# A change to a kernel

A Trainium2 kernel in Tile for eight cores. Each change is traced through the code before it is run; then its result is given, and at the end why.

## The inputs

From the reference program:

~~~python
D_MODEL = 1024
BATCH = 1
SEQ = 1024
DEPTH = 2
DEC_BATCH = 1
DEC_SEQ = 512
PAST_LEN = 128
N_META = 16
HEAD_DIM = 64
BLOCK = 128
WINDOW = 128
ROPE_THETA = 10000.0
EPS = 1e-6
NEG_INF = -1e30
A_WIDTH = D_MODEL // 2
A_HEADS = A_WIDTH // HEAD_DIM
A_KV_HEADS = A_HEADS // 4
A_GROUP = A_HEADS // A_KV_HEADS
B_WIDTH = D_MODEL - A_WIDTH
B_VDIM = 2 * HEAD_DIM
B_HEADS = B_WIDTH // B_VDIM
MIX_WIDTH = A_WIDTH + B_WIDTH
A_Q = A_HEADS * HEAD_DIM
A_KV = A_KV_HEADS * HEAD_DIM
B_QK = 2 * B_HEADS * HEAD_DIM
IN_SIZES = (A_Q, A_KV, A_KV, A_WIDTH, B_QK, B_QK, B_WIDTH, B_WIDTH)
IN_WIDTH = A_Q + 2 * A_KV + A_WIDTH + 2 * B_QK + 2 * B_WIDTH
kernel_name = 'hymba_style_window_gqa_diff_attn_encoder'
_drawn_inputs = setup_float32
def setup_float32(seed: int = 0) -> dict:
    key = jax.random.key(0)
    ks = jax.random.split(key, 14)
    f32 = jnp.float32
    return {
        'x_prompt': jax.random.normal(ks[0], (BATCH, SEQ, D_MODEL), f32),
        'x_sample': jax.random.normal(ks[1], (DEC_BATCH, DEC_SEQ, D_MODEL), f32),
        'meta_tokens': jax.random.normal(ks[2], (N_META, D_MODEL), f32),
        'w_in': jax.random.normal(ks[3], (DEPTH, D_MODEL, IN_WIDTH), f32) * D_MODEL ** -0.5,
        'w_out': jax.random.normal(ks[4], (DEPTH, MIX_WIDTH, D_MODEL), f32) * MIX_WIDTH ** -0.5,
        'pre_norm_g': 1.0 + 0.02 * jax.random.normal(ks[5], (DEPTH, D_MODEL), f32),
        'post_norm_g': 1.0 + 0.02 * jax.random.normal(ks[6], (DEPTH, D_MODEL), f32),
        'sink_logits': 0.5 * jax.random.normal(ks[7], (DEPTH, A_HEADS), f32),
        'lambda_q1': 0.1 * jax.random.normal(ks[8], (DEPTH, HEAD_DIM), f32),
        'lambda_k1': 0.1 * jax.random.normal(ks[9], (DEPTH, HEAD_DIM), f32),
        'lambda_q2': 0.1 * jax.random.normal(ks[10], (DEPTH, HEAD_DIM), f32),
        'lambda_k2': 0.1 * jax.random.normal(ks[11], (DEPTH, HEAD_DIM), f32),
        'subln_g': 1.0 + 0.02 * jax.random.normal(ks[12], (DEPTH, B_VDIM), f32),
    }
def setup_float32(seed=0):
    import zlib
    import numpy as np
    out = dict(_drawn_inputs(seed))
    spreads = {}
    factors = {}
    for name, (base, spread) in spreads.items():
        noise = np.random.default_rng([zlib.crc32(name.encode()), seed]).standard_normal(out[name].shape)
        drawn = base * np.exp(spread * noise) if base else spread * noise
        out[name] = __import__('jax').numpy.asarray(drawn.astype(out[name].dtype))
    for name, factor in factors.items():
        out[name] = (out[name] * factor).astype(out[name].dtype)
    return out
def setup_inputs():
    return {k: jnp.asarray(v).astype(jnp.bfloat16) for k, v in setup_float32(0).items()}
~~~

## The kernel

This version passes the check below. Parts that the changes do not touch are left out, as marked.

~~~python
import math
from contextlib import ExitStack
import numpy as np
import ml_dtypes
import concourse.bass as bass
from concourse import mybir
from concourse.libnrt import PhysicalAddress, get_dma_mask_from_physical, logical_to_physical_core_id
F32 = mybir.dt.float32
BF = mybir.dt.bfloat16
ALU = mybir.AluOpType
ACTF = mybir.ActivationFunctionType
AX = mybir.AxisListType
# ... lines 13 to 15 left out
T = 196
# ... lines 17 to 62 left out
def emit(tc, ins, outs, tabs, safe, flag):
    tab_d, cst_d, mm_d = tabs
    nc = tc.nc
    V, A, P, G = nc.vector, nc.scalar, nc.tensor, nc.gpsimd
# ... lines 67 to 74 left out
    with tc.sbuf_pool(name="const", bufs=1) as cp, \
# ... lines 76 to 79 left out
        def big(name):
            return pp.tile([128, 2, 512], F32, name=name, tag="big", bufs=2)
        def acc(name, dt=F32):
            return pp.tile([128, 512 if dt == F32 else 1024], dt, name=name, tag="acc", bufs=3)
        def misc(name, dt=F32):
            return pp.tile([128, 512 if dt == F32 else 1024], dt, name=name, tag="misc", bufs=1)
        A.preload_act_table_set(LOADSETS)
        with tc.manual_schedule():
            ends = {}
            def open_gather():
                ends["P"] = wp.tile([128, 8, 1024], BF, name="ea", tag="w_aq")
                ends["S"] = wp.tile([64, 8, 1024], BF, name="eb", tag="w_ag") if safe else wp.tile([128, 4, 1024], BF, name="eb", tag="w_bk")
# ... lines 92 to 169 left out
            W = {}
            def load_w(l, nm):
                off, n = w_specs[nm]
                if nm in ("aq", "ag"):
                    W[nm[1], l] = wp.tile([128, 8, 1024], BF, name=f"w_{nm}{l}", tag=f"w_{nm}")
# ... lines 175 to 196 left out
            if safe:
# ... lines 198 to 202 left out
                V.tensor_scalar(sink8[:], sinkf[:], 8.0, None, ALU.mult)
# ... lines 204 to 211 left out
            def vectors(r0, r1):
                pv = misc(f"pvec{r0}", BF)
# ... lines 214 to 235 left out
            PAs = {s: ap.tile([128, FS[s] // 16 if s == "P" else 4, 3, 128], BF, name=f"PA{s}") for s in "PS"}
            V.tensor_copy(VBs[:, 4:6, 128], vm[:])
            V.tensor_copy(VAs[:, 4:6, 64], vm[:])
            xT, hT, sq = {}, {}, {}
# ... lines 240 to 242 left out
            for s, x, n in (("S", xb, 68), ("P", xa, 128)):
                F = FS[s]
                newT(xT, "xT", s, 0), newT(hT, "hT", s, 0), newT(sq, "sq", s, 0, 1)
                pt = acc(f"ptx{s}", BF)
                ptv = pt[:, 0:8 * F].rearrange("p (c t) -> p c t", t=F)
                for c in range(8):
                    P.transpose(ptv[:, c, :], x[0:n, 128 * c:128 * c + 128], ident[0:n, 0:n])
                g_b = vec[:, 0:8].unsqueeze(2).to_broadcast([128, 8, F])
                A.activation(sq[s][:], ptv, ACTF.Square)
                V.tensor_tensor(hT[s][:], ptv, g_b, ALU.mult)
                V.tensor_copy(xT[s][:], ptv)
            def rsqrt(out, in_, n, nparts=128, tmp=None):
                t = out if tmp is None else tmp
                A.activation(t, in_, ACTF.Ln, bias=epst[0:nparts, 0:1], scale=1.0 / n)
                A.activation(out, t, ACTF.Exp, scale=-0.5)
# ... lines 258 to 261 left out
            def small_vectors():
                vectors(16, 34)
                for l in range(2):
                    V.tensor_scalar(sublns[:, l:l + 1], vec[:, 32 + l:33 + l], 1.0 - lam_init[l], None, ALU.mult)
                lprod = cp.tile([128, 2, 2, 64], F32, name="lprod")
                V.tensor_tensor(lprod[:].rearrange("p a l d -> p a (l d)"), lamv[:, 0::2, :], lamv[:, 1::2, :], ALU.mult)
                lsum = cp.tile([128, 2, 2], F32, name="lsum")
                V.tensor_reduce(lsum[:].rearrange("p a l -> p (a l)"), lprod[:].rearrange("p a l d -> p (a l) d"), AX.X, ALU.add)
                A.activation(lsum[:], lsum[:], ACTF.Exp)
# ... lines 271 to 273 left out
            for l in range(2):
                if l == 0:
                    rstd, cs, rtk, ys = {}, {}, {}, {}
                def prenorm(s, l=l):
                    F = FS[s]
                    pss = misc(f"pss{s}{l}")
# ... lines 280 to 290 left out
                    V.tensor_tensor(c2[:], tab[:, :, T0[s]:T0[s] + F], rstd[s].unsqueeze(1).to_broadcast([128, 2, F]), ALU.mult)
                    cs[s] = c2
                def proj(out, w, n, s):
                    F = FS[s]
                    for k in range(8):
                        for i in range(n):
                            P.matmul(out[:, i * F:(i + 1) * F], w[:, k, 128 * i:128 * i + 128], hT[s][:, k, :],
                                         start=(k == 0 and i == 0), stop=(k == 7), skip_group_check=True)
                    return out[:, 0:n * F].rearrange("p (i t) -> p i t", t=F)
                def rope(src, n, outf, s, name):
                    F = FS[s]
                    raw = dp.tile([128, 4, F], BF, name=name + "raw", tag="raw" + s)
                    A.activation(raw[:, 0:n, :], src, ACTF.Copy)
                    def fin():
                        t1 = dp.tile([128, 4, F], BF, name=name + "t1", tag="t1" + s)
                        t2 = dp.tile([128, 4, F], BF, name=name + "t2", tag="t2" + s)
                        pr = acc(f"{name}rot")
                        prv = pr[:, 0:n * F].rearrange("p (b t) -> p b t", t=F)
                        P.matmul(prv, rot, raw[:, 0:n, :], start=True, stop=True)
                        V.tensor_tensor(t1[:, 0:n, :], raw[:, 0:n, :], cs[s][:, 0, :].unsqueeze(1).to_broadcast([128, n, F]), ALU.mult)
                        V.tensor_tensor(t2[:, 0:n, :], prv, cs[s][:, 1, :].unsqueeze(1).to_broadcast([128, n, F]), ALU.mult)
                        return outf(t1, t2)
                    return fin
                (sndk, sndq, K, ra, rb, sbv, sav, rbv, rav, rvP), cc = opened.pop() if opened else open_collective(l)
                if True:
# ... lines 316 to 323 left out
                    def stage_kv(s):
                        t = proj(big(f"pkv{s}{l}")[:, 0, :], W["kv", l], 2 if s == "S" else 1, s)
                        F = FS[s]
                        def out_ak(t1, t2):
# ... lines 328 to 331 left out
                            if s == "S":
                                avc = dp.tile([128, F], BF, name=f"avc{l}", tag="avc", bufs=1)
                                V.tensor_tensor(avc[:], t[:, 1, :], rstd[s], ALU.mult)
# ... lines 335 to 338 left out
                    def stage_bk(s):
                        t = proj(big(f"pbk{s}{l}")[:, 0, :], W["bk", l], 4, s)
# ... lines 341 to 345 left out
                    def stage_q(s, h):
                        nm = "aq" if h == 0 else "bq"
                        t = proj(big(f"pq{h}{s}{l}")[:, 0, :], W[nm, l], 4, s)
                        def out_q(t1, t2):
                            for e in range(2):
                                r = slice(64 * e, 64 * e + 64)
                                done["q" + str(h), s] = V.tensor_tensor(sndq[s][64 * h:64 * h + 64, e::2, :], t1[r], t2[r], ALU.add)
                            r = slice(64 * h, 64 * h + 64)
                            a2a(Q["AB"[h], s][r], sndq[s][r])
                        return rope(t, 4, out_q, s, f"q{h}{s}{l}")
                    def stage_v(s):
                        t = big(f"pv{s}{l}")
                        F = FS[s]
                        if s == "S":
                            tv = proj(t[:, 0, :], W["bv", l], 4, s)
                        else:
                            for k in range(8):
                                P.matmul(t[:, 1, 0:128], hT[s][:, k, :], W["kv", l][:, k, 128:256], start=(k == 0), stop=(k == 7))
                            for k in range(8):
                                P.matmul(t[:, 0, :], hT[s][:, k, :], W["bv", l][:, k, :], start=(k == 0), stop=(k == 7))
                        def fin():
                            if s == "S":
                                V.tensor_tensor(sbv[:, 0::2, :], tv, rstd[s].unsqueeze(1).to_broadcast([128, 4, F]), ALU.mult)
                                done["v", s] = V.tensor_copy(sbv[:, 1::2, :], sbv[:, 0::2, :])
                                a2a(rbv[:], sbv[:])
                                return
                            sv = sndv[:].rearrange("p (a b) f -> p a b f", b=4)
                            avt = t[:, 1, 0:128].rearrange("p (a d) -> p a d", d=64).unsqueeze(2).to_broadcast([128, 2, 4, 64])
                            A.activation(sv[:, :, :, 129:193], avt, ACTF.Copy, scale=rtk[s])
                            bvt = t[:, 0, :].rearrange("p (a d) -> p a d", d=128)
                            A.activation(sndv[:, 0::2, 0:128], bvt, ACTF.Copy, scale=rtk[s])
                            done["v", s] = V.tensor_copy(sndv[:, 1::2, 0:128], sndv[:, 0::2, 0:128])
# ... lines 378 to 404 stand in the diff
                    def unpack(dst, src, n):
                        V.tensor_copy(dst[:, 0:512].rearrange("p (r t) -> p r t", t=64), src[0:n, :, 0:64])
                        V.tensor_copy(dst[:, 512:640].rearrange("p (r t) -> p r t", t=16), src[0:n, :, 52:68])
                    def unpack_S():
                        unpack(Kx, K["S"], 128)
                        unpack(rax, rav, 64)
                        unpack(rvx, rbv, 128)
                    def operands_S():
                        for j0, n in ((0, 4), (4, 1)):
                            pt = acc(f"pvt{l}{j0}", BF)
                            ptv = pt[:].rearrange("p (c t) -> p c t", t=256)
                            for i in range(n):
                                c = slice(128 * (j0 + i), 128 * (j0 + i) + 128)
                                P.transpose(ptv[:, i, 0:128], rvx[:, c], ident)
                                P.transpose(ptv[:, i, 128:192], rax[:, c], ident[0:64, 0:64])
                            if j0 == 0:
                                A.activation(VBs[:, 0:4, 0:128], ptv[:, :, 0:128], ACTF.Copy)
                                V.tensor_copy(VAs[:, 0:4, 0:64], ptv[:, :, 128:192])
                            else:
                                for i in range(2):
                                    V.tensor_scalar(VBs[:, 4 + i, 0:128], ptv[:, 0, 0:128], vm[:, i:i + 1], None, ALU.mult)
                                    V.tensor_scalar(VAs[:, 4 + i, 0:64], ptv[:, 0, 128:192], vm[:, i:i + 1], None, ALU.mult)
# ... lines 427 to 443 left out
                    def put(s, half, dst0, dst1, src, rl, n):
# ... lines 445 to 447 left out
                        if s == "P":
                            m = V.tensor_tensor(t[:, dst0:dst1, :], src, rlb, ALU.mult)
                        else:
                            V.tensor_tensor(t[:, 2 * dst0:2 * dst1:2, :], src[0:64], rlb[0:64], ALU.mult)
                            m = V.tensor_tensor(t[:, 2 * dst0 + 1:2 * dst1:2, :], src[64:128], rlb[64:128], ALU.mult)
# ... lines 453 to 457 left out
                    def masked(t, h, s, j):
                        nb = NB[s]
                        if h == "A" and j < nb:
# ... lines 461 to 463 left out
                            P.matmul(tw[:, 0::2, :], ident, masks, start=True, stop=False, skip_group_check=True)
                            P.matmul(tw[:, d0:d0 + b1 - b0, :], ksrc(s, j), qsrc("A", s, b0, b1), start=False, stop=True, skip_group_check=True)
# ... lines 466 to 470 left out
                    def meta_scores(out, h, s, b):
                        mk = mmask[:, int(s == "S"), :].unsqueeze(1).to_broadcast([128, 4, 128])
                        P.matmul(out, ident, mk, start=True, stop=False, skip_group_check=True)
                        P.matmul(out, ksrc(s, NB[s]), qsrc(h, s, b, b + 4), start=False, stop=True, skip_group_check=True)
                    def maxima(h, s):
                        nb = NB[s]
                        mx = dp.tile([128, 8, 128], BF, name=f"mx{h}{s}{l}", tag="yn", bufs=1)
                        V.memset(mx[:], -1e30)
                        for j in range(nb + 1):
                            v, b0, b1 = masked(big(f"smx{h}{s}{l}{j}"), h, s, j)
                            V.tensor_tensor(mx[:, b0:b1, :], mx[:, b0:b1, :], v, ALU.max)
                        pt = misc(f"pmx{h}{s}{l}", BF)
                        ptv = pt[:].rearrange("p (c t) -> p c t", t=128)
                        for b in range(nb):
                            P.transpose(ptv[:, b, :], mx[:, b, :], ident)
                        mq = dp.tile([128, 8], F32, name=f"mq{h}{s}{l}", tag="mq")
                        V.tensor_reduce(mq[:, 0:nb], ptv[:, 0:nb, :], AX.X, ALU.max)
                        mb = dp.tile([128, 8], BF, name=f"mb{h}{s}{l}", tag="mb")
                        if h == "A":
                            V.tensor_scalar(mq[:, 0:nb], mq[:, 0:nb], sink8[:, l:l + 1], None, ALU.max)
                        V.tensor_copy(mb[:, 0:nb], mq[:, 0:nb])
                        MB[h, s] = ap.tile([128, 8, 128], BF, name=f"MB{h}{s}{l}", tag="yP")
                        V.tensor_scalar(MB[h, s][:, 0:nb, :], mb[:, 0:nb].unsqueeze(2).to_broadcast([128, nb, 128]), -1.0, None, ALU.mult)
                        if h == "A":
                            esq[s] = dp.tile([128, 8], F32, name=f"esq{s}{l}", tag="esq")
                            A.activation(esq[s][:, 0:nb], mb[:, 0:nb], ACTF.Exp, scale=-SC, bias=sinkf[:, l:l + 1])
                    def submax(out, h, s, b):
                        if safe:
                            P.matmul(out, MB[h, s][:, b, :], ident, start=False, stop=True, skip_group_check=True)
                    def steps_A(s):
                        nb = NB[s]
                        ro = 0 if s == "P" else 8
                        so["A", s] = dp.tile([128 if s == "P" else 64, 8, 64], BF, name=f"soA{s}{l}", tag=f"soA{s}", bufs=1)
# ... lines 504 to 509 left out
                        def mm(b, lhs, rhs, stop):
                            g = b // 4
                            if g not in accs:
                                accs[g] = acc(f"oa{l}{s}{g}")
                            m = P.matmul(av(b), lhs, rhs, start=g not in first, stop=stop, skip_group_check=True)
                            first.setdefault(g, m)
                        def scores(j0):
                            if safe and j0 == 0:
                                maxima("A", s)
                            t = big(f"sa{l}{s}{j0}")
                            for i in range(2):
# ... lines 521 to 524 left out
                                P.matmul(tw[:, 0::2, :], ident, masks, start=True, stop=False, skip_group_check=True)
                                P.matmul(tw[:, d0:d0 + b1 - b0, :], ksrc(s, j), qsrc("A", s, b0, b1), start=False, stop=True, skip_group_check=True)
                                for b in range(b0, b1):
                                    submax(tw[:, d0 + b - b0, :], "A", s, b)
                            A.activation(PA[:, j0:j0 + 2].rearrange("p j d t -> p j (d t)"), t[:, :, 0:384], ACTF.Exp, scale=SC)
                        def outputs(j0):
                            for j in (j0, j0 + 1):
                                for b in range(max(j - 1, 0), min(j + 2, nb)):
                                    mm(b, PA[:, j, b - j + 1, :], vsrc("A", s, j), False)
                        def scores_m():
                            t = big(f"sam{l}{s}")
# ... lines 536 to 542 left out
                            A.activation(PAm[:], t[:, 0:ng, :].rearrange("p a t -> p (a t)"), ACTF.Exp, scale=SC)
                        def outputs_m():
                            for b in range(nb):
                                mm(b, PAm[:, b * 128:(b + 1) * 128], vsrc("A", s, nb), True)
# ... lines 547 to 557 left out
                    def steps_B(s):
# ... lines 559 to 563 left out
                        def scores(j):
                            if safe and j == 0:
                                maxima("B", s)
                            t = big(f"sb{l}{s}{j}")
# ... lines 568 to 575 left out
                            A.activation(pb[:, 0:nb * 128], t[:, 0:nb // 4, :].rearrange("p a t -> p (a t)"), ACTF.Exp, scale=SC)
                            pbs[j] = pb
                        def outputs(j):
                            for b in range(nb):
                                g, i = divmod(b, 3)
                                if j == 0 and i == 0:
                                    accs[g] = acc(f"ob{l}{s}{g}")
                                m = P.matmul(accs[g][:, 129 * i:129 * i + 129], pbs[j][:, 128 * b:128 * b + 128], vsrc("B", s, j),
                                             start=(j == 0 and i == 0), stop=(j == nb), skip_group_check=True)
# ... lines 585 to 588 left out
                                    V.reciprocal(rl, v[:, :, 128])
                                    put(s, "B", 3 * g, 3 * g + n, v[:, :, 0:128], rl, n)
                            if j == nb:
                                send_o(s, "B")
                        return [(lambda j=j: scores(j), lambda j=j: outputs(j)) for j in range(nb + 1)]
                    def pipeline(steps, extra={}):
# ... lines 595 to 602 stand in the diff
                        groups = []
                        esm = es if not safe else dp.tile([16, 4], F32, name="esm", tag="esm")
                        def safe_scores():
                            mxm = dp.tile([128, 4, 16], BF, name="mxm", tag="mxm")
                            V.memset(mxm[:], -1e30)
                            mbm = dp.tile([16, 4], BF, name="mbm", tag="mbm")
                            MBm = dp.tile([16, 4, 128], BF, name="MBm", tag="MBm")
                            for p in range(2):
                                ms = misc(f"ms{p}")
                                col = gi = 0
                                for h, w in (("B", 129), ("A", 65)):
                                    for s in "PS":
# ... lines 615 to 617 left out
                                        for j in (range(NB[s] + 1) if h == "B" else (0, NB[s])):
                                            o = ms[:, col:col + 16]
                                            mk = mmask[:, int(s == "S"), 0:16] if j == NB[s] else masks[:, 0, 112:128] if h == "A" else None
                                            if mk is not None:
                                                P.matmul(o, ident, mk, start=True, stop=False, skip_group_check=True)
                                            P.matmul(o, ksrc(s, j), qm, start=mk is None, stop=True, skip_group_check=True)
                                            if p == 0:
                                                V.tensor_tensor(mxm[:, gi, :], mxm[:, gi, :], o, ALU.max)
                                            else:
                                                P.matmul(o, MBm[:, gi, :], ident[0:16, 0:16], start=False, stop=True, skip_group_check=True)
                                            tl.append((j, col))
                                            col += 16
                                        gi += 1
                                        if p == 1:
                                            groups.append((h, w, s, tl))
                                if p == 0:
                                    pt = acc("pmxm", BF)
                                    ptv = pt[:].rearrange("p (c t) -> p c t", t=128)
                                    for gi in range(4):
                                        P.transpose(ptv[0:16, gi, :], mxm[:, gi, :], ident)
                                    mqm = dp.tile([16, 4], F32, name="mqm", tag="mqm")
                                    V.tensor_reduce(mqm[:], ptv[0:16, 0:4, :], AX.X, ALU.max)
                                    V.tensor_scalar(mqm[:, 2:4], mqm[:, 2:4], sink8[0:16, l:l + 1], None, ALU.max)
                                    V.tensor_copy(mbm[:], mqm[:])
                                    V.tensor_scalar(MBm[:], mbm[:].unsqueeze(2).to_broadcast([16, 4, 128]), -1.0, None, ALU.mult)
                                    A.activation(esm[:], mbm[:], ACTF.Exp, scale=-SC, bias=sinkf[0:16, l:l + 1])
                            A.activation(PQ[:, 0:288], ms[:, 0:288], ACTF.Exp, scale=SC)
                        def scores():
                            if safe:
                                return safe_scores()
                            ms = misc("ms")
                            col = 0
                            for h, w in (("B", 129), ("A", 65)):
                                for s in "PS":
# ... lines 652 to 654 left out
                                    for j in (range(NB[s] + 1) if h == "B" else (0, NB[s])):
                                        P.matmul(ms[:, col:col + 16], ksrc(s, j), qm, start=True, stop=True)
                                        tl.append((j, col))
                                        col += 16
                                    groups.append((h, w, s, tl))
                            A.activation(PQ[:, 0:288], ms[:, 0:288], ACTF.Exp, scale=SC)
                            for c0 in (224, 256):
                                V.tensor_tensor(PQ[:, c0:c0 + 16], PQ[:, c0:c0 + 16], keep[:, 112:128], ALU.mult)
                        def outputs():
                            sma = ap.tile([16, 2, 64], BF, name="sma")
                            smb = ap.tile([16, 2, 128], BF, name="smb")
                            mo = misc("mo")
                            off = 0
                            for gi, (h, w, s, tl) in enumerate(groups):
                                for i, (j, c0) in enumerate(tl):
# ... lines 670 to 672 left out
                            for gi, (h, w, s, tl) in enumerate(groups):
                                rl = rls[0:16, 24 + gi:25 + gi]
                                si = int(s == "S")
                                if h == "B":
                                    V.reciprocal(rl, mo[0:16, off + 128:off + 129])
                                    V.tensor_scalar(smb[:, si, :], mo[0:16, off:off + 128], rl, None, ALU.mult)
                                else:
                                    V.tensor_scalar(rl, mo[0:16, off + 64:off + 65], esm[0:16, gi:gi + 1] if safe else es[0:16, l:l + 1], None, ALU.add)
                                    V.reciprocal(rl, rl)
                                    V.tensor_scalar(sma[:, si, :], mo[0:16, off:off + 64], rl, None, ALU.mult)
# ... lines 683 to 685 left out
                        return [(scores, outputs)]
                    og = {}
                    ow = {}
                    def owner_diff(s):
                        n = FS[s] if (l == 0 or s == "P") else 64
                        b = rb[s]
# ... lines 692 to 698 stand in the diff
                        def fin():
                            V.tensor_reduce(dss[0:n], dsq[0:n], AX.X, ALU.add)
                            rsqrt(dss[0:n], dss[0:n], 128, n)
                            return lambda: V.tensor_tensor(dn[0:n], dd[0:n], dss[0:n].unsqueeze(2).to_broadcast([n, 4, 128]), ALU.mult)
                        return fin
                    def owner_TA(s):
                        n = 128
                        og[s] = dp.tile([128, 8, FS[s]], BF, name=f"og{s}{l}", tag=f"og{s}", bufs=1)
                        pt = misc(f"pta{s}{l}", BF)
                        ptv = pt[:].rearrange("p (c t) -> p c t", t=128)
                        a2 = ra[s][0:n].rearrange("p r d -> p (r d)")
                        for c in range(4):
                            P.transpose(ptv[:, c, 0:n], a2[:, 128 * c:128 * c + 128], ident[0:n, 0:n])
                        return lambda: V.tensor_tensor(og[s][:, 0:4, 0:n], ptv[:, 0:4, 0:n], gate[s][:, 0:4, 0:n], ALU.mult)
                    def owner_TB(s):
                        n = 128
                        pt = misc(f"ptb{s}{l}", BF)
                        ptv = pt[:].rearrange("p (c t) -> p c t", t=128)
                        for c in range(4):
                            P.transpose(ptv[:, c, 0:n], ow[s][0:n, c, :], ident[0:n, 0:n])
                        return lambda: V.scalar_tensor_tensor(og[s][:, 4:8, 0:n], ptv[:, 0:4, 0:n], sublns[:, l:l + 1], gate[s][:, 4:8, 0:n], ALU.mult, ALU.mult)
                    def owner_T(s):
                        n = FS[s] if (l == 0 or s == "P") else 64
                        og[s] = dp.tile([128, 8, FS[s]], BF, name=f"og{s}{l}", tag=f"og{s}", bufs=1)
                        pt = misc(f"pt{s}{l}", BF)
                        ptv = pt[:].rearrange("p (c t) -> p c t", t=128)
                        a2 = ra[s][0:n].rearrange("p r d -> p (r d)")
                        for c in range(4):
                            P.transpose(ptv[:, c, 0:n], a2[:, 128 * c:128 * c + 128], ident[0:n, 0:n])
                        for c in range(4):
                            P.transpose(ptv[:, 4 + c, 0:n], ow[s][0:n, c, :], ident[0:n, 0:n])
                        def fin():
                            V.tensor_tensor(og[s][:, 0:4, 0:n], ptv[:, 0:4, 0:n], gate[s][:, 0:4, 0:n], ALU.mult)
                            V.scalar_tensor_tensor(og[s][:, 4:8, 0:n], ptv[:, 4:8, 0:n], sublns[:, l:l + 1], gate[s][:, 4:8, 0:n], ALU.mult, ALU.mult)
                        return fin
                    class Out:
                        def __init__(self, s, l=l):
# ... lines 736 to 739 left out
                            if s == "S":
                                t = big(f"po{s}{l}")
                                self.banks = [t[:, b, 0:4 * F].rearrange("p (c t) -> p c t", t=F) for b in range(2)]
                            else:
                                self.banks = [acc(f"po{s}{l}{b}")[:].rearrange("p (c t) -> p c t", t=F) for b in range(2)]
                        def mm(self, k0, k1):
                            for k in range(k0, k1):
                                for c in range(8):
                                    P.matmul(self.banks[c // 4][:, c % 4, :], W["out", self.l][:, k, 128 * c:128 * c + 128], og[self.s][:, k, 0:self.F],
                                             start=(k == 0 and c % 4 == 0), stop=(k == 7), skip_group_check=True)
                        def evac(self):
                            for b in range(2):
                                c = slice(4 * b, 4 * b + 4)
                                g0 = 16 + 8 * self.l + 4 * b
                                A.activation(self.sq[:, c, :], self.banks[b], ACTF.Square)
                                V.tensor_tensor(self.pog[:, c, :], self.banks[b], vec[:, g0:g0 + 4].unsqueeze(2).to_broadcast([128, 4, self.F]), ALU.mult)
                        def total(self):
                            s, l, F = self.s, self.l, self.F
                            pso = misc(f"pso{s}{l}")
# ... lines 759 to 763 left out
                            return self.fin
                        def fin(self):
                            s, l, F = self.s, self.l, self.F
                            xo, x1 = xT[s], newT(xT, "xT", s, l + 1)
                            if l == 0:
                                newT(hT, "hT", s, 1), newT(sq, "sq", s, 1, 1)
                            for c in (slice(0, 4), slice(4, 8)):
                                V.tensor_tensor(self.pog[:, c, :], self.pog[:, c, :], self.rs[:].unsqueeze(1).to_broadcast([128, 4, F]), ALU.mult)
                                V.tensor_tensor(x1[:, c, 0:F], self.pog[:, c, :], xo[:, c, 0:F], ALU.add)
                                if l == 0:
                                    A.activation(sq[s][:, c, :], x1[:, c, :], ACTF.Square)
                                    V.tensor_tensor(hT[s][:, c, :], x1[:, c, :], vec[:, 8 + c.start:8 + c.stop].unsqueeze(2).to_broadcast([128, 4, F]), ALU.mult)
                    x1s = {}
                    def to_tokens(dst, s):
                        n = 128 if s == "P" else 64
                        pt = acc("x1t" + s, BF)
                        for c in range(8):
                            P.transpose(pt[0:n, 128 * c:128 * c + 128], xT[s][:, c, 0:n], ident)
                        V.tensor_copy(dst[:], pt[0:n, :])
                    def out1():
                        wo = W["out", 1]
                        ys["P"] = ap.tile([128, 1024], BF, name="yP")
                        t = [acc(f"py{h}") for h in range(2)]
                        def mms(h, k0):
                            for k in range(k0, k0 + 4):
# ... lines 789 to 791 left out
                    def out1b(t, mms, hook):
# ... lines 793 to 798 left out
                        for h in range(2):
                            A.activation(jk[:, 512 * h:512 * h + 512], t[h][:], ACTF.Square, accum_out=yss[:, h:h + 1])
                        V.tensor_tensor(yss[:, 0:1], yss[:, 0:1], yss[:, 1:2], ALU.add)
                        rsqrt(yss[:, 0:1], yss[:, 0:1], 1024)
                        def half(h):
                            c = slice(512 * h, 512 * h + 512)
                            if h == 0:
                                V.scalar_tensor_tensor(yn[:, c], t[h][:], yss[:, 0:1], pgb[:, c], ALU.mult, ALU.mult)
                                A.activation(jk[:, 512:1024], t[1][:], ACTF.Copy, scale=yss[:, 0:1])
                            else:
                                V.tensor_tensor(yn[:, c], jk[:, c], pgb[:, c], ALU.mult)
                            V.tensor_tensor(ys["P"][:, c], yn[:, c], x1s["P"][:, c], ALU.add)
                        return half
                    def run(items):
                        pend = []
                        for it in list(items) + [None] * 3:
                            new = [it() if it else None]
                            pend = [f for f in [g() for g in pend] + new if callable(f)]
                    def k_(f, *a):
                        return lambda: f(*a)
                    def with_loads(f, args, key, *loads):
                        def go():
                            g = f(*args)
                            def h():
                                r = g()
                                for nm in loads:
                                    for d in (load_wout(l) if nm == "out" else load_w(l, nm)):
                                        after(d, done[key])
                                return r
                            return h
                        return go
                    attn = steps_A("S") + steps_B("S")
# ... lines 831 to 876 stand in the diff
                        owner_TB("P")()
                        oS.evac()
                        oS.total()
                        oP.mm(4, 8)
                        oS.fin()
                        oP.evac()
                    else:
                        prenorm("S")
                        run([k_(stage_kv, "S"), k_(stage_bk, "S"), (lambda oP=oP: oP.total()), k_(stage_q, "S", 0), k_(stage_v, "S"), k_(stage_q, "S", 1)])
                        prenorm("P")
                        def q0P():
                            g = stage_q("P", 0)
                            def fin():
                                unpack_S()
                                g()
                            return fin
                        run([k_(stage_kv, "P"), k_(stage_bk, "P"), q0P, with_loads(stage_v, ("P",), ("v", "P"), "ag"), operands_S])
                        last = with_loads(stage_q, ("P", 1), ("q1", "P"), "bg")()
                        def loads1():
                            for d in load_wout(1):
# ... lines 897 to 929 stand in the diff
                        oS.evac()
                        if not safe:
                            check(cc)
                        oS.total()
                        oS.fin()
                        ys["S"] = ap.tile([64, 1024], BF, name="yS", tag="xb")
                        half = pyA(lambda: to_tokens(ys["S"], "S"))
# ... lines 937 to 947 left out
~~~

## The check

Each version is built for the chip and then run in the instruction-level simulator with its race detector on. The run must end, and the outputs must be finite and agree with the reference within bounds. A version can fail by a data race, a semaphore race, a deadlock, NaN or inf, wrong values, a read of memory that it has not written, or a refusal by the build. The simulator fills memory that was never written with NaN and refuses most reads of bytes that still belong to an earlier tile. Tile gives a tile its slot at its first write; tiles of one tag take their slots in the order in which the code first writes them, while other ready work may be reordered; a deadlock over slots is found when the kernel is built. The race detector takes semaphore waits and drains, with what follows from them, as order. Queue order serves between TensorE's matmuls and transposes, except in the row-tile case below; on another engine it does not order a compute instruction's write after an earlier compute instruction's read, whatever the distance. It also counts as data races, when nothing orders them, two engines on one PSUM bank and 32-partition quadrant, reads included; two matmuls from different row tiles of one tiling mode into one bank and quadrant; and two Pool instructions in which different Q7 cores both read or both write the same 16 partitions, the cores being counted from each operand's start partition. A wait on an engine's compute instruction covers its earlier compute instructions. Most reads of SBUF or PSUM bytes last written under another tensor's name are refused, padding included.

## Change 1, to the kernel above

~~~diff
--- before.py
+++ after.py
@@ -378,27 +378,46 @@
                             a2a(rvP[:], sndv[:])
                         return fin
                     gate = {}
-                    def stage_gate(s, h):
+                    def gate_mm(s, h, pool):
                         F = FS[s]
-                        if h == 0:
-                            gate[s] = dp.tile([128, 8, F], BF, name=f"gate{s}{l}", tag=f"gate{s}", bufs=1)
-                        t = proj(big(f"pg{h}{s}{l}")[:, 0, :], W["ag" if h == 0 else "bg", l], 4, s)
+                        box = []
+                        def piece(k0, n):
+                            if not box:
+                                box.append(pool(f"pg{h}{s}{l}"))
+                                if h == 0:
+                                    gate[s] = dp.tile([128, 8, F], BF, name=f"gate{s}{l}", tag=f"gate{s}", bufs=1)
+                            w = W["ag" if h == 0 else "bg", l]
+                            for k in range(k0, k0 + n):
+                                for i in range(4):
+                                    P.matmul(box[0][:, i * F:(i + 1) * F], w[:, k, 128 * i:128 * i + 128], hT[s][:, k, :],
+                                             start=(k == 0 and i == 0), stop=(k == 7), skip_group_check=True)
+                        n = 2 if s == "P" else 4
+                        return [lambda k0=k0: piece(k0, n) for k0 in range(0, 8, n)], box
+                    def gate_fin(s, h, box):
                         F = FS[s]
-                        def fin(split=False):
-                            z = dp.tile([128, 4, F], BF, name=f"z{s}{l}{h}", tag="z" + s)
-                            e = dp.tile([128, 4, F], F32, name=f"e{s}{l}{h}", tag="e" + s, bufs=1)
+                        z = dp.tile([128, 4, F], BF, name=f"z{s}{l}{h}", tag="z" + s)
+                        e = dp.tile([128, 4, F], F32, name=f"e{s}{l}{h}", tag="e" + s, bufs=1)
+                        sg = dp.tile([128, 4, F], BF, name=f"sg{s}{l}{h}", tag="sg" + s)
+                        def f0():
+                            t = box[0][:, 0:4 * F].rearrange("p (i t) -> p i t", t=F)
                             V.tensor_tensor(z[:], t, rstd[s].unsqueeze(1).to_broadcast([128, 4, F]), ALU.mult)
                             V.tensor_scalar(e[:], z[:], -40.0, None, ALU.max)
                             A.activation(e[:], e[:], ACTF.Exp, scale=-1.0)
+                        def f1():
                             A.activation(e[:], e[:], ACTF.Ln, bias=epst[:, 1:2])
-                            sg = dp.tile([128, 4, F], BF, name=f"sg{s}{l}{h}", tag="sg" + s)
-                            def fin1():
-                                A.activation(sg[:], e[:], ACTF.Exp, scale=-1.0)
-                                return fin2
-                            def fin2():
-                                V.tensor_tensor(gate[s][:, 4 * h:4 * h + 4, :], sg[:], z[:], ALU.mult)
-                            return fin1 if split else fin1()
-                        return fin
+                        def f2():
+                            A.activation(sg[:], e[:], ACTF.Exp, scale=-1.0)
+                        def f3():
+                            V.tensor_tensor(gate[s][:, 4 * h:4 * h + 4, :], sg[:], z[:], ALU.mult)
+                        return [f0, f1, f2, f3]
+                    def gate_steps(s, h):
+                        mm, box = gate_mm(s, h, misc)
+                        fin = []
+                        def f(i):
+                            if not fin:
+                                fin.extend(gate_fin(s, h, box))
+                            fin[i]()
+                        return mm + [lambda i=i: f(i) for i in range(4)]
                     Kx = ap.tile([128, 640], BF, name=f"Kx{l}", tag="Kx")
                     rvx = ap.tile([128, 640], BF, name=f"rvx{l}", tag="rvx")
                     rax = ap.tile([64, 640], BF, name=f"rax{l}", tag="rax")
@@ -595,8 +614,8 @@
                         for i in range(len(steps) + 2):
                             if i < len(steps):
                                 steps[i][0]()
-                            if i in extra:
-                                extra[i]()
+                            for f in extra.get(i, ()):
+                                f()
                             if i >= 2:
                                 steps[i - 2][1]()
                     def step_metas():
@@ -692,7 +711,10 @@
                         dd = dp.tile([128, 4, 128], F32, name=f"dd{l}{s}", tag="dd", bufs=1)
                         V.scalar_tensor_tensor(dd[0:n], b[0:n, 1::2, :], nlam[0:n, l:l + 1], b[0:n, 0::2, :], ALU.mult, ALU.add)
                         dsq = dp.tile([128, 4, 128], F32, name=f"dsq{l}{s}", tag="dsq", bufs=1)
-                        A.activation(dsq[0:n], dd[0:n], ACTF.Square)
+                        if s == "S":
+                            V.tensor_tensor(dsq[0:n], dd[0:n], dd[0:n], ALU.mult)
+                        else:
+                            A.activation(dsq[0:n], dd[0:n], ACTF.Square)
                         dss = dp.tile([128, 4], F32, name=f"dss{l}{s}", tag="dss")
                         dn = dp.tile([128, 4, 128], BF, name=f"dn{l}{s}", tag="dn")
                         ow[s] = dn
@@ -831,46 +853,52 @@
                     if l == 0:
                         prenorm("S"), prenorm("P")
                         def opS():
-                            unpack_S()
                             operands_S()
                             A.activation(es[:], sinkt[:], ACTF.Exp)
+                        last = []
+                        def q1S():
+                            unpack_S()
+                            return stage_q("S", 1)
                         run([k_(stage_kv, "S"), k_(stage_kv, "P"), k_(stage_bk, "S"), k_(stage_bk, "P"),
                              k_(stage_q, "S", 0), k_(stage_q, "P", 0), with_loads(stage_v, ("S",), ("v", "S"), "ag"), k_(stage_v, "P"),
-                             k_(stage_q, "S", 1), opS])
-                        last = with_loads(stage_q, ("P", 1), ("q1", "P"), "bg", "out")()
+                             q1S, lambda: last.append(with_loads(stage_q, ("P", 1), ("q1", "P"), "bg", "out")()), opS])
                         def loads1():
                             for nm in ("kv", "bk", "aq"):
                                 after(load_w(1, nm)[0], done["oA", "P"])
                         attn += step_metas() + steps_A("P") + steps_B("P")
-                        pend = []
-                        def gates_a():
-                            pend.append(stage_gate("S", 0))
-                            pend.append(stage_gate("P", 0))
-                            flush()
-                        def flush():
-                            pend[:] = [f for f in [g() for g in pend] if callable(f)]
-                        gp = {}
+                        extra, gp = {}, {}
+                        def put_at(i, *fs):
+                            for j, f in enumerate(fs):
+                                extra.setdefault(i + j, []).append(f)
                         def at(k, f):
                             def go():
                                 gp[k] = f()
                             return go
-                        pipeline(attn, {0: last, 1: gates_a, 3: flush, 8: small_vectors, 11: lambda: pend.append(stage_gate("S", 1)), 12: flush,
-                                        13: flush, 16: loads1, 17: at("d", lambda: owner_diff("S")()), 18: lambda: gp["d"](),
-                                        20: at("T", k_(owner_T, "S")), 21: lambda: gp["T"]()})
-                        g1 = stage_gate("P", 1)
+                        put_at(0, last[0])
+                        put_at(0, *gate_steps("P", 0))
+                        put_at(4, *gate_steps("S", 0))
+                        put_at(7, small_vectors)
+                        put_at(11, *gate_steps("S", 1))
+                        put_at(16, loads1)
+                        put_at(17, at("d", lambda: owner_diff("S")()), lambda: gp["d"](), at("T", k_(owner_T, "S")), lambda: gp["T"]())
+                        pipeline(attn, extra)
+                        mm, box = gate_mm("P", 1, acc)
+                        for f in mm:
+                            f()
+                        g1 = gate_fin("P", 1, box)
                         for nm in ("bv", "bq"):
                             after(load_w(1, nm)[0], done["oB", "P"])
                         ogA = owner_TA("P")
-                        g1 = g1(True)
+                        g1[0](), g1[1]()
                         ogA()
                         d = owner_diff("P")
                         stack.close()
                         opened.append(open_collective(1))
-                        g1 = g1()
+                        g1[2]()
                         oS = Out("S")
                         oS.mm(0, 8)
                         d = d()
-                        g1()
+                        g1[3]()
                         d()
                         oP = Out("P")
                         oP.mm(0, 4)
@@ -897,33 +925,37 @@
                                 after(d, done["oB", "S"])
                         x1s["P"] = ap.tile([128, 1024], BF, name="x1P", tag="xa")
                         attn += steps_A("P") + steps_B("P")
-                        pend = []
-                        def gates_S():
-                            pend.append(stage_gate("S", 0))
-                            pend.append(stage_gate("S", 1))
-                            flush()
-                        def flush():
-                            pend[:] = [f for f in [g() for g in pend] if callable(f)]
-                        gp = {}
+                        extra, gp = {}, {}
+                        def put_at(i, *fs):
+                            for j, f in enumerate(fs):
+                                extra.setdefault(i + j, []).append(f)
                         def at(k, f):
                             def go():
                                 gp[k] = f()
                             return go
-                        pipeline(attn, {0: last, 8: gates_S, 9: flush, 10: lambda: (flush(), loads1()), 12: lambda: to_tokens(x1s["P"], "P"),
-                                        13: at(0, k_(stage_gate, "P", 0)), 14: at(0, lambda: gp[0]()), 15: lambda: (gp[0](), at("d", lambda: owner_diff("S")())()),
-                                        16: lambda: gp["d"](), 19: lambda: owner_TA("P")(), 20: at("T", k_(owner_T, "S")),
-                                        21: lambda: gp["T"]()})
+                        put_at(0, last)
+                        put_at(1, *gate_steps("P", 0))
+                        put_at(5, *gate_steps("S", 0))
+                        put_at(7, *gate_steps("S", 1))
+                        put_at(10, loads1)
+                        put_at(12, lambda: to_tokens(x1s["P"], "P"))
+                        put_at(14, at("d", lambda: owner_diff("S")()), lambda: gp["d"]())
+                        put_at(17, at("A", k_(owner_TA, "P")), lambda: gp["A"](), at("T", k_(owner_T, "S")), lambda: gp["T"]())
+                        pipeline(attn, extra)
                         stack.close()
                         cc = open_gather()
                         eb, ea = ends["S"], ends["P"]
-                        g1 = stage_gate("P", 1)
-                        g1 = g1(True)
+                        mm, box = gate_mm("P", 1, acc)
+                        for f in mm:
+                            f()
+                        g1 = gate_fin("P", 1, box)
+                        g1[0](), g1[1]()
                         d = owner_diff("P")
-                        g1 = g1()
+                        g1[2]()
                         oS = Out("S")
                         oS.mm(0, 8)
                         d = d()
-                        g1()
+                        g1[3]()
                         d()
                         pyA = out1()
                         owner_TB("P")()
~~~

### Trace

1. The hunks, in order.
 - `stage_gate` (matmuls into a `big` tile) becomes `gate_mm`, `gate_fin` and `gate_steps`. The PSUM tile now comes from a passed pool: `misc` inside the pipeline, `acc` after it. Matmuls are cut into pieces, two k for P and four for S.
 - `pipeline`: `extra[i]` becomes a list of functions.
 - `owner_diff`: for S, the square moves from the Scalar to the Vector engine, SBUF `dd` to `dsq`.
 - Layer 0: `unpack_S` moves before `stage_q("S", 1)`, the last q projection of P moves before `opS`, and a new table of extras is set.
 - Layer 1: a new table of extras; the P second gate uses `acc`.

2. `owner_diff`, square on Vector. `V.tensor_tensor(dsq[0:n], dd[0:n], dd[0:n], ALU.mult)` takes two SBUF inputs starting at partition 0, one quadrant, fp32. `dd` is written under that name by the line above on the same engine, and Tile sets the wait. It closes.

3. Layer 0 run list. Does `unpack_S` read receive buffers before their sends are issued? `run` calls `it()` first, then the pending functions. `stage_v("S")` is item 6 and its `fin`, with `a2a(rbv[:], sbv[:])`, runs in trip 7; `q1S` is trip 8. The sends are issued first; the a2a waits are in left-out lines. The `last.append(...)` lambda returns None, so nothing extra enters `pend`, and `rope` copies its `big` tile into `raw` at once. `last[0]` is filled before `put_at(0, last[0])`. Nothing fails on the printed lines.

4. Weights. `gate_steps("S", 1)` at trip 11 reads `W["bg", 0]`, whose load is issued by `last[0]` at trip 0. The `ag` load is issued at `stage_v("S")`'s `fin`. Both precede their use. `gate_mm` looks W up at call time inside `piece`.

5. The Vector and Scalar tiles of the gates. In layer 1, S0 has pieces at 5 and 6, then f0 at 7, f1 at 8, f2 at 9, f3 at 10; S1 has pieces at 7 and 8 and f0 at 9. Tag `eS` has one slot: S0's f2 (last reader of `e`) stands before S1's f0 in `extra[9]`, because S0 was put in first. `z` and `sg` of S0 live to trip 10 while S1's `z` starts at 9; the `dp` default count is left out, though tiles that want one slot say `bufs=1`. No failure shown.

6. The `misc` tag: `bufs=1`. A gate tile takes the slot at its first matmul and gives it up after f0 has read it. Step counts: `Kx` has 640 columns, five blocks, so S has nb 4: `steps_A("S")` 3 steps, `steps_B("S")` 5. P has nb 8: 5 and 9. Layer 0: A of S 0-2, B of S 3-7, metas 8, A of P 9-13, B of P 14-22.

7. Layer 0, ordinary path. P0: pieces at 0, 1, 2, 3, f0 at 4. S0: pieces at 4, 5, f0 at 6; in `extra[4]` P0's f0 comes before S0's piece. `small_vectors` at 7 takes `misc` after S0's f0. Metas take `ms` at 8 and `mo` at 10. S1: 11, 12, f0 at 13. `owner_T` takes it at 19 and `fin` reads at 20. No two overlap with `safe` false.

8. Does another user of `misc` stand between P0's first piece and its f0 with `safe` true? `steps_B`'s `scores` has `if safe and j == 0: maxima("B", s)`, and `maxima` has `pt = misc(f"pmx{h}{s}{l}", BF)` followed by `P.transpose(ptv[:, b, :], mx[:, b, :], ident)`. For S that is trip 3. `pipeline` calls `steps[i][0]()` before the extras of i, so the order is:
 - trips 0 to 2: P0 matmuls k 0-5 into the `misc` tile `pg0P0`;
 - trip 3, score part: `pmxBS0` transposes, wanting the same single slot;
 - trip 3, extra: P0 matmuls k 6, 7;
 - trip 4: f0, the Vector read of the P0 tile.
 The transpose cannot have the slot until f0 has read the gate tile. f0 needs the k 6, 7 matmuls, which stand behind the transpose on TensorE. On Vector, `V.tensor_reduce(mq...)` reads the transposes and stands ahead of f0. That is a cycle.

9. Could reordering break it? The k 6, 7 matmuls depend only on `hT` and W, so a free scheduler could issue them first. The code is under `with tc.manual_schedule()`, whose name says that the written order is kept; its definition is not printed. The Trainium skill's TensorE page says matmuls start and complete in program order, with only weight loads pulled ahead, so the queue does not resolve it. With the written order kept, the cycle stands.

10. Layer 1 repeats it. There are no metas, so A of S is 0-2, B of S 3-7 and A of P starts at 8. P0: pieces 1-4, f0 at 5; `maxima("B", "S")` at trip 3 falls inside. S1: pieces 7, 8, f0 at 9; `maxima("A", "P")` at trip 8 falls inside. No `safe` test guards any `put_at`. The earlier version kept gate sums in `big`, so `misc` was free at those trips.

11. Is the safe form built? The calls of `emit` are left out. `emit` takes `safe` and `flag`, `if not safe: check(cc)` tests in the ordinary path, and the safe bodies are full. This reads as a fallback emitted in the same kernel, so its slots are resolved at the build.

12. Gate P1 after the pipeline uses `acc`, three slots. The last three `ob` tiles are read by `put` inside the pipeline, and f0 of P1 comes before `Out("P")` takes two. It closes.

13. Weighing. The only fault found is the single `misc` slot held across trips while `maxima` asks for it in the safe form, three times over. It is met on every pass under written order, and the build finds a deadlock over slots. The doubt is whether the safe form is built and whether order is strict. Forecast: a slot deadlock at `pmxBS0`.

Verdict before the run: it deadlocks (chance of passing: 23 in 100).

### Result

The version deadlocked.

~~~text
concourse.bass_interp.DeadlockException: Deadlock detected!
Tile pmxBS0_5262 (needed by I-5263, InstMatmult from kernel.py::504) is waiting for a slot of tag 'misc' of pool 'ps' (bufs=1); all of that tag's slots are held by pg0P0_5193.
If the tiles on a line above must be live at the same time, raise bufs= for their tag or give some of them another tag.
Core 0, ins I-5264, InstMatmult from kernel.py::504 deadlocked waiting for instruction I-5263, InstMatmult from kernel.py::504 to start in instruction I-5264
Core 0, ins I-5265, InstMatmult from kernel.py::504 deadlocked waiting for instruction I-5263, InstMatmult from kernel.py::504 to start in instruction I-5265
Core 0, ins I-5268, InstTensorReduce from kernel.py::506 deadlocked waiting for instruction I-5263, InstMatmult from kernel.py::504 to complete in instruction I-5268
Core 0, ins I-5268, InstTensorReduce from kernel.py::506 deadlocked waiting for instruction I-5265, InstMatmult from kernel.py::504 to complete in instruction I-5268
Core 0, ins I-5268, InstTensorReduce from kernel.py::506 deadlocked waiting for instruction I-5266, Inst
~~~

## Trying a fix

Steps 8 and 10 found this fault: `pmxBS0_5262` wants the one slot of tag 'misc' for I-5263 (line 504), and `pg0P0_5193` holds it; the message is cut after I-5268. `maxima` needs a PSUM slot that no gate keeps across trips. `acc` has three, of which the attention sums hold at most two there.

~~~diff
--- before.py
+++ after.py
@@ -499,5 +499,5 @@
                             v, b0, b1 = masked(big(f"smx{h}{s}{l}{j}"), h, s, j)
                             V.tensor_tensor(mx[:, b0:b1, :], mx[:, b0:b1, :], v, ALU.max)
-                        pt = misc(f"pmx{h}{s}{l}", BF)
+                        pt = acc(f"pmx{h}{s}{l}", BF)
                         ptv = pt[:].rearrange("p (c t) -> p c t", t=128)
                         for b in range(nb):
~~~

At layer 0 trips 0, 3, 9, 14 and layer 1 trips 0, 3, 8, 13, `oa` or `ob` tiles hold no, one or two `acc` slots, so the third serves `pmx`, and the reduce of the same trip frees it. `to_tokens` at trip 12 is read before 13, and P's three `ob` tiles come later. Remaining `misc` users fall outside the gate windows. The risk is a left-out `acc` or `misc` user, or a fault of the moved receives that the build stop hid. Chance of passing: 77 in 100.

The patched version passed the check.

The run confirms that the slot cycle is gone and that the safe form builds with every gate placement of the change kept. The printed lines do not show whether the check also executed that form. The patched version was not run on a chip. The patch cures the fault. It gives up the third `acc` slot, for as long as `pmx` lives, beside the attention sums. The printed lines show no other `misc` user inside a gate's window.

## Why change 1 failed

The rule, from the code and the message: with `bufs=1`, a `misc` tile keeps the tag's only slot from its first write to its last reader, so another `misc` tile that the code first writes between a gate's first piece and its `f0` waits for that `f0`. In written order this is a deadlock when, as here, a later piece of the gate stands behind that write on TensorE, or when a reader of the other tile stands ahead of `f0` on Vector. Before the change `stage_gate` kept its sums in `big` tiles, which left `misc` free for `maxima`. The gates may now keep `misc` across trips, because `maxima` no longer asks for it.

On a chip. The build stops while the instructions are being ordered, so no program exists and nothing reaches a chip.

The trace in hindsight. Steps 8 and 10 decided it, and they hold on recount. Two doubts are settled. Step 11 inferred the safe form from left-out calls of `emit`: `maxima` is called only under `if safe`, so a deadlock at its tile shows that this form is built. Step 9 leaned on the name `manual_schedule`: the deadlock shows that no reordering freed the slot. The two layer 1 overlaps of step 10, at trips 3 and 8, were not reported by the run, which stopped at the first; the patched version keeps those gate placements and removes both clashes with the same edit to `maxima`. Steps 3 and 5 left parts open on unprinted lines; the patched version passed with those parts unchanged.

To carry over. When an accumulation is spread over pipeline trips in a tag with one slot, list every other user of that tag between its first matmul and its last reader, including code built only under a flag such as `safe`, and the order of calls within a trip.
